# A change to a kernel

A Trainium2 kernel in Tile for eight cores. Each change is traced through the code before it is run; then its result is given, and at the end why.

## The inputs

From the reference program:

~~~python
D_MODEL = 1024
BATCH = 1
SEQ = 512
DEPTH = 2
CHUNK = 64
N_META = 16
WINDOW = 128
WINDOW_CHUNKS = WINDOW // CHUNK
HEAD_DIM = 64
ATTN_WIDTH = D_MODEL // 2
N_Q_HEADS = ATTN_WIDTH // HEAD_DIM
N_KV_HEADS = max(1, N_Q_HEADS // 4)
GQA_GROUP = N_Q_HEADS // N_KV_HEADS
KV_WIDTH = N_KV_HEADS * HEAD_DIM
ROPE_THETA = 10000.0
POOL_WIDTH = D_MODEL - ATTN_WIDTH
POOL_SIZES = (2, 4, 8, 16)
N_POOL_GROUPS = len(POOL_SIZES)
POOL_GROUP = POOL_WIDTH // N_POOL_GROUPS
IN_WIDTH = ATTN_WIDTH + 2 * KV_WIDTH + POOL_WIDTH
MIX_WIDTH = ATTN_WIDTH + POOL_WIDTH
D_FF = ((8 * D_MODEL // 3 + 127) // 128) * 128
CONV_WIDTH = 3
EPS = 1e-6
NEG_INF = -1e30
kernel_name = "hymba_swa_sink_pool_convffn"
_drawn_inputs = setup_float32
def setup_float32(seed: int = 0) -> dict:
    key = jax.random.key(0)
    ks = jax.random.split(key, 17)
    def nrm(k, shape, scale):
        return scale * jax.random.normal(k, shape, jnp.float32)
    return {
        "x": nrm(ks[0], (BATCH, SEQ, D_MODEL), 1.0),
        "meta_tokens": nrm(ks[1], (N_META, D_MODEL), 1.0),
        "attn_norm_g": 1.0 + nrm(ks[2], (DEPTH, D_MODEL), 0.02),
        "w_in": nrm(ks[3], (DEPTH, D_MODEL, IN_WIDTH), D_MODEL ** -0.5),
        "q_norm_g": 1.0 + nrm(ks[4], (DEPTH, HEAD_DIM), 0.02),
        "k_norm_g": 1.0 + nrm(ks[5], (DEPTH, HEAD_DIM), 0.02),
        "sinks": nrm(ks[6], (DEPTH, N_Q_HEADS), 0.5),
        "w_pool": nrm(ks[7], (DEPTH, N_POOL_GROUPS, POOL_GROUP, POOL_GROUP), POOL_GROUP ** -0.5),
        "pool_scale": 1.0 + nrm(ks[8], (DEPTH, POOL_WIDTH), 0.02),
        "w_out": nrm(ks[9], (DEPTH, MIX_WIDTH, D_MODEL), MIX_WIDTH ** -0.5),
        "ffn_norm_g": 1.0 + nrm(ks[10], (DEPTH, D_MODEL), 0.02),
        "w_gate": nrm(ks[11], (DEPTH, D_MODEL, D_FF), D_MODEL ** -0.5),
        "w_up": nrm(ks[12], (DEPTH, D_MODEL, D_FF), D_MODEL ** -0.5),
        "conv_w": nrm(ks[13], (DEPTH, CONV_WIDTH, D_FF), CONV_WIDTH ** -0.5),
        "conv_b": nrm(ks[14], (DEPTH, D_FF), 0.01),
        "w_down": nrm(ks[15], (DEPTH, D_FF, D_MODEL), D_FF ** -0.5),
    }
def setup_float32(seed=0):
    import zlib
    import numpy as np
    out = dict(_drawn_inputs(seed))
    spreads = {}
    factors = {'attn_norm_g': 3.397,
     'q_norm_g': 8.0,
     'k_norm_g': 8.0,
     'sinks': 8.0,
     'pool_scale': 3.806,
     'ffn_norm_g': 2.938,
     'conv_b': 8.0}
    for name, (base, spread) in spreads.items():
        noise = np.random.default_rng([zlib.crc32(name.encode()), seed]).standard_normal(out[name].shape)
        drawn = base * np.exp(spread * noise) if base else spread * noise
        out[name] = __import__('jax').numpy.asarray(drawn.astype(out[name].dtype))
    for name, factor in factors.items():
        out[name] = (out[name] * factor).astype(out[name].dtype)
    return out
def setup_inputs():
    return {k: jnp.asarray(v).astype(jnp.bfloat16) for k, v in setup_float32(0).items()}
~~~

## The kernel

This version passes the check below. Parts that the changes do not touch are left out, as marked.

~~~python
import numpy as np
import ml_dtypes
from concourse import mybir
import concourse.bass as bass
from concourse.replica_groups import PhysicalAddress, get_dma_mask_from_physical, logical_to_physical_core_id
F32 = mybir.dt.float32
BF = mybir.dt.bfloat16
ACT = mybir.ActivationFunctionType
ALU = mybir.AluOpType
AX = mybir.AxisListType
G8 = [list(range(8))]
CORES = ("core_a", "core_b", "hbm")
DEPTH, D, T, OWN, META, HID = 2, 1024, 80, 64, 16, 352
EPS = 1e-6
POOLS = (2, 4, 8, 16)
HT = (128, 128, 96)
def input_shard_spec():
    return {
        "x": (None, CORES, None),
        "w_gate": (None, None, CORES),
        "w_up": (None, None, CORES),
        "w_down": (None, CORES, None),
        "conv_w": (None, None, CORES),
        "conv_b": (None, CORES),
    }
# ... lines 26 to 31 left out
    mask = np.zeros((8, 1, 145), np.float32)
# ... lines 33 to 64 left out
    return sel.astype(bf), rope, amat.astype(bf), ahalo.astype(bf), mask.astype(bf), perm, blk.astype(bf), np.eye(128, dtype=np.float32)
def kernel(tc, ins, outs):
    nc = tc.nc
    out = outs[0]
    sel_t, rope_t, a_t, ah_t, mask_t, perm_t, blk_t, eye_t = [nc.inline_tensor(a, name=f"tab{i}") for i, a in enumerate(_tables())]
    eyeb_t = nc.inline_tensor(np.eye(128).astype(ml_dtypes.bfloat16), name="tabeyeb")
    import contextlib
    with contextlib.ExitStack() as es:
        cst = es.enter_context(tc.sbuf_pool(name="cst", bufs=1))
        wts = es.enter_context(tc.sbuf_pool(name="wts", bufs=1))
        wk = es.enter_context(tc.sbuf_pool(name="wk", bufs=2))
        wk1 = es.enter_context(tc.sbuf_pool(name="wk1", bufs=1))
        psp = es.enter_context(tc.psum_pool(name="psp", bufs=1))
        def ps(shape, dt=F32, *, bank):
            n = 1
            for s in shape[1:]:
                n *= s
            full = psp.tile([128, 512], F32, name=f"ps{bank}")
            ap = full[:] if dt == F32 else full[:].bitcast(dt)
            ap = ap[0:shape[0], 0:n]
            if len(shape) == 3:
                ap = ap.rearrange("p (a b) -> p a b", b=shape[2])
            elif len(shape) == 4:
                ap = ap.rearrange("p (a b c) -> p a b c", b=shape[2], c=shape[3])
            return ap
        mm = nc.tensor.matmul
        V, S, P = nc.vector, nc.scalar, nc.gpsimd
        ET = mybir.EngineType
        es.enter_context(tc.manual_schedule(engines={ET.PE, ET.Activation, ET.DVE, ET.SP}))
        SYNC = mybir.DependencyInfo(mybir.DependencyClass.Sync, mybir.DependencyReason.DATA)
        def after(dma, gate):
            tc.add_manual_dep(dma.ins, gate.ins.name, SYNC, reason="load order")
        def bc(ap, shape):
            return ap.to_broadcast(shape)
        xt = cst.tile([T, D], BF, name="xt")
        eyeb = cst.tile([128, 128], BF, name="eyeb")
        stg = cst.tile([4, 128], BF, name="stg")
        sks = cst.tile([2, 8], BF, name="sks")
        sta = cst.tile([16, 128], BF, name="sta")
        stb = cst.tile([48, 128], BF, name="stb")
        V.memset(stb[:], 0.0)
        nc.sync.dma_start(out=xt[0:64, :], in_=ins["x"][0])
        nc.sync.dma_start(out=xt[64:80, :], in_=ins["meta_tokens"][:, :])
        S.dma_start(out=eyeb[:], in_=eyeb_t[:, :])
        S.dma_start(out=sta[:], in_=ins["attn_norm_g"].rearrange("l (k p) -> (l k) p", p=128))
        S.dma_start(out=stg[2:4, 0:64], in_=ins["k_norm_g"][:, :])
        S.dma_start(out=stg[0:2, 0:64], in_=ins["q_norm_g"][:, :])
        S.dma_start(out=sks[:, 0:8], in_=ins["sinks"][:, :])
        pidP = nc.gpsimd.partition_id()
        W = []
        for l in range(DEPTH):
            W.append(dict(
                win=wts.tile([128, 8, 768], BF, name=f"win{l}"),
                wq=wts.tile([128, 8, 4, 2, 64], BF, name=f"wq{l}"),
                wout=wts.tile([128, 8, D], BF, name=f"wout{l}"),
                wpool=wts.tile([128, 4, 128], BF, name=f"wpool{l}"),
                wg=wts.tile([128, 8, 384], BF, name=f"wg{l}"),
                wu=wts.tile([128, 8, HID], BF, name=f"wu{l}"),
                wd=wts.tile([128, 3, D], BF, name=f"wd{l}"),
            ))
        rope = cst.tile([128, 2, T], F32, name="rope")
        amat = cst.tile([T, 4, T], BF, name="amat")
        ahal = cst.tile([16, 4, T], BF, name="ahal")
        mrow = cst.tile([1, 145], BF, name="mrow")
        perm = cst.tile([128, 128], F32, name="perm")
        blk = cst.tile([128, 128], BF, name="blk")
        eye = cst.tile([128, 128], F32, name="eye")
        sel = cst.tile([8, 5, 128], BF, name="sel")
        def ld_kv(l, ks):
            src = ins["w_in"][l].rearrange("(k p) c -> p k c", p=128)
            return nc.sync.dma_start(out=W[l]["win"][:, ks, 0:256], in_=src[:, ks, 512:768])
        def ld_u(l, ks):
            src = ins["w_in"][l].rearrange("(k p) c -> p k c", p=128)
            return nc.sync.dma_start(out=W[l]["win"][:, ks, 256:768], in_=src[:, ks, 768:1280])
        QT = []
        def ld_q(l, ks):
            src = ins["w_in"][l].rearrange("(k p) c -> p k c", p=128)
            i = len(QT)
            qt = wk1.tile([128, 4, 512], BF, name=f"qt{i}", tag=("xall0", "xall1", "ys0", "ys1")[i])
            QT.append(qt)
            return nc.sync.dma_start(out=qt[:], in_=src[:, ks, 0:512])
        def cp_q(l, half, eng):
            ks = slice(4 * half, 4 * half + 4)
            for a in range(2):
                dst = W[l]["wq"][:, ks, :, a, :]
                src = QT[2 * l + half][:, :, 256 * a:256 * a + 256].rearrange("p k (s d) -> p k s d", d=64)
                if eng is S:
                    S.activation(dst, src, ACT.Copy)
                else:
                    eng.tensor_copy(dst, src)
        def ld_wpool(l):
            return nc.sync.dma_start(out=W[l]["wpool"][:], in_=ins["w_pool"][l].rearrange("g c d -> c g d"))
        def ld_wout_hi(l):
            wo = ins["w_out"][l]
            return [nc.sync.dma_start(out=W[l]["wout"][:, k:k + 2, :], in_=wo[128 * k:128 * k + 256, :].rearrange("(k p) c -> p k c", p=128))
                    for k in (4, 6)]
        def ld_wout_lo(l, aa=(0, 1)):
            wo = ins["w_out"][l]
            return [nc.sync.dma_start(out=W[l]["wout"][64 * a:64 * a + 64, 0:4, :],
                                      in_=wo[256 * a:256 * a + 256, :].rearrange("(s d) c -> d s c", d=64)) for a in aa]
        def ld_gu(l):
            return [nc.sync.dma_start(out=W[l][n][:, :, 0:HID], in_=ins[s][l].rearrange("(k p) c -> p k c", p=128))
                    for n, s in (("wg", "w_gate"), ("wu", "w_up"))]
        def ld_d(l):
            return [nc.sync.dma_start(out=W[l]["wd"][:, 0:2, :], in_=ins["w_down"][l, 0:256, :].rearrange("(k p) c -> p k c", p=128)),
                    nc.sync.dma_start(out=W[l]["wd"][0:96, 2, :], in_=ins["w_down"][l, 256:352, :])]
        K0, K1 = slice(0, 4), slice(4, 8)
        S.preload_act_table_set("natural_log_exp_and_others")
# ... lines 173 to 177 left out
        P.dma_start(out=rope[:], in_=rope_t[bass.ds(pidP, 1)].rearrange("o p a t -> (o p) a t"))
        P.dma_start(out=perm[:], in_=perm_t[:, :])
        P.dma_start(out=blk[:], in_=blk_t[:, :])
        P.dma_start(out=mrow[:], in_=mask_t[bass.ds(pidP, 1)].rearrange("o p t -> (o p) t"))
        P.dma_start(out=sel[:], in_=sel_t[:, :, :])
        P.dma_start(out=amat[:], in_=a_t[bass.ds(pidP, 1)].rearrange("o p a t -> (o p) a t"))
        P.dma_start(out=ahal[:], in_=ah_t[bass.ds(pidP, 1)].rearrange("o p a t -> (o p) a t"))
        P.dma_start(out=stb[16:24, :], in_=ins["pool_scale"].rearrange("l (k p) -> (l k) p", p=128))
        P.dma_start(out=stb[0:16, :], in_=ins["ffn_norm_g"].rearrange("l (k p) -> (l k) p", p=128))
        for b in range(3):
            P.dma_start(out=stb[24 + 6 * b:30 + 6 * b, 0:HT[b]],
                        in_=ins["conv_w"].rearrange("l i h -> (l i) h")[:, 128 * b:128 * b + HT[b]])
            P.dma_start(out=stb[42 + 2 * b:44 + 2 * b, 0:HT[b]], in_=ins["conv_b"][:, 128 * b:128 * b + HT[b]])
        ones = cst.tile([128, 128], BF, name="ones")
        V.memset(ones[:], 1.0)
        onesd = cst.tile([128, 128], BF, name="onesd")
        V.memset(onesd[:], 1.0 / 128)
        pmx = cst.tile([128, T + 1], BF, name="pmx")
        V.memset(pmx[:], 0.0)
        gat = cst.tile([128, 3, 18], BF, name="gat")
        gat2 = cst.tile([128, 530], BF, name="gat2")
        V.memset(gat[:, :, 0:2], 0.0)
        wz = cst.tile([128, 512], BF, name="wz")
        V.memset(wz[:], 0.0)
        pidV = nc.vector.partition_id()
        kall = cst.tile([128, 9, 64], F32, name="kall")
        vall = cst.tile([64, 9, 128], BF, name="vall")
        uall = cst.tile([16, 9, 512], BF, name="uall")
# ... lines 206 to 208 left out
        def spin(n, bank):
            wp = ps([128, 512], bank=bank)
            for i in range(n):
                mm(wp, lhsT=wz[:, 0:128], rhs=wz[:], start=(i == 0), stop=(i == n - 1))
        spin(5, 0)
        h = wk.tile([128, 8, T], F32, name="h")
        xps = []
        for half in range(2):
            xp = ps([128, 4, T], BF, bank=1 + half)
            for k in range(4):
                kk = half * 4 + k
                nc.tensor.transpose(xp[:, k, :], xt[:, kk * 128:kk * 128 + 128], eyeb[0:T, 0:T])
            xps.append(xp)
        sap = ps([128, 16], BF, bank=3)
        nc.tensor.transpose(sap, sta[:], eyeb[0:16, 0:16])
        spin(4, 4)
        vec = cst.tile([128, 16], F32, name="vec")
        vgs = cst.tile([128, 6], F32, name="vgs")
        V.tensor_copy(vec[:], sap)
        V.tensor_copy(h[:, 0:4, :], xps[0])
        S.activation(h[:, 4:8, :], xps[1], ACT.Copy)
        qg = cst.tile([128, 2], F32, name="qg")
        snt = cst.tile([8, 2], BF, name="snt")
        vecb = cst.tile([128, 48], F32, name="vecb")
        def late_stg():
            V.tensor_copy(stg[:, 64:128], stg[:, 0:64])
            stp = ps([128, 6], BF, bank=6)
            nc.tensor.transpose(stp[:, 0:4], stg[:], eyeb[0:4, 0:4])
            nc.tensor.transpose(stp[0:8, 4:6], sks[:], eyeb[0:2, 0:2])
            V.tensor_copy(vgs[:, 0:4], stp[:, 0:4])
            V.tensor_copy(snt[:], stp[0:8, 4:6])
            V.tensor_scalar(qg[:], vgs[:, 0:2], 0.125, None, op0=ALU.mult)
        def late_vecb():
            sbp = ps([128, 48], BF, bank=2)
            nc.tensor.transpose(sbp, stb[:], eyeb[0:48, 0:48])
            V.tensor_copy(vecb[:], sbp)
        def norm_in(h, l, a, b, hg, hi, lo, sq, part):
            ks = slice(a, b)
            if part == 0:
                V.tensor_tensor(hg[:, ks, :], h[:, ks, :], bc(vec[:, 8 * l + a:8 * l + b].unsqueeze(2), [128, b - a, T]), ALU.mult)
                r = S.activation(hi[:, ks, :], hg[:, ks, :], ACT.Copy)
                S.activation(sq[:, ks, :], h[:, ks, :], ACT.Square)
                return r
            else:
                V.tensor_tensor(lo[:, ks, :], hg[:, ks, :], hi[:, ks, :], ALU.subtract)
        def rms_tiles():
            return (wk1.tile([128, 8, T], F32, name="hg"), wk1.tile([128, 8, T], BF, name="hi"),
                    wk1.tile([128, 8, T], BF, name="lo"), wk1.tile([128, 8, T], BF, name="sq"))
        hg, hi, lo, sq = rms_tiles()
        norm_in(h, 0, 0, 4, hg, hi, lo, sq, 0)
        hii = norm_in(h, 0, 4, 8, hg, hi, lo, sq, 0)
        norm_in(h, 0, 0, 4, hg, hi, lo, sq, 1)
        norm_in(h, 0, 4, 8, hg, hi, lo, sq, 1)
        cp_q(0, 0, V)
        d = ld_u(0, K0)
        after(d, hii)
        ld_u(0, K1)
        ld_wpool(0)
        def sinks_and_mask(l):
            sc = [ps([128, 2, 145], bank=6), ps([128, 307], bank=7)]
            sm = sc[1][:, 290:307]
            sc[1] = sc[1][:, 0:290].rearrange("p (a b) -> p a b", b=145)
            for a in range(2):
                for pr in range(2):
                    mm(sc[a][:, pr, 80:145], lhsT=ones[0:1, :], rhs=mrow[:, 80:145], start=(pr == 0), stop=False, skip_group_check=True)
                    mm(sc[a][:, pr, 144:145], lhsT=sel[:, 2 * a + pr, :], rhs=snt[:, l:l + 1], start=False, stop=True, skip_group_check=True)
            mm(sm[:, 16:17], lhsT=sel[:, 4, :], rhs=snt[:, l:l + 1], start=False, stop=True, skip_group_check=True)
            return sc, sm
        for l in range(DEPTH):
            w = W[l]
# ... lines 279 to 281 left out
            ms = ps([128, T], bank=1)
            def kmm(src, k, first, end):
                mm(kp, lhsT=w["win"][:, k, 0:128], rhs=src[:, k, :], start=first, stop=end)
            def qmm(src, k, first, end, ss=range(4)):
                for s in ss:
                    mm(qp[s // 2][:, s % 2, :], lhsT=w["wq"][:, k, s].rearrange("p a d -> p (a d)"), rhs=src[:, k, :],
                       start=(first and s % 2 == 0), stop=end, skip_group_check=True)
            vp = ps([T, 128], bank=4)
            up = ps([T, 512], bank=5)
            def vmm(k):
                mm(vp, lhsT=hi[:, k, :], rhs=w["win"][:, k, 128:256], start=(k == 0), stop=(k == 7))
            def umm(k):
                mm(up, lhsT=hi[:, k, :], rhs=w["win"][:, k, 256:768], start=(k == 0), stop=(k == 7))
            et = wk1.tile([128, T], BF, name="et")
            ks_ = wk1.tile([128, T], F32, name="ks")
            sqk = wk1.tile([128, T], BF, name="sqk")
            for k in range(4):
                kmm(hi, k, k == 0, False)
            if l == 0:
                for k in range(4):
                    kmm(lo, k, False, False)
            else:
                for k in range(4):
                    qmm(hi, k, k == 0, False)
# ... lines 306 to 311 left out
                    kmm(lo, k, False, False)
            for k in range(4, 8):
                kmm(lo, k, False, k == 7)
            for k in range(8):
                mm(ms, lhsT=ones[:], rhs=sq[:, k, :], start=(k == 0), stop=(k == 7))
            if l == 0:
                late_stg()
                for k in range(4):
                    qmm(hi, k, k == 0, False)
            S.activation(ks_[:], kp, ACT.Copy, scale=vgs[:, 2 + l:3 + l])
            S.activation(sqk[:], kp, ACT.Square)
            V.tensor_scalar(et[:], ms, EPS / D, EPS * EPS, op0=ALU.mult, op1=ALU.add)
            if l == 1:
                for k in range(4):
# ... lines 326 to 338 left out
            if l == 1:
                for k in range(4, 8):
                    vmm(k)
            else:
                for k in range(4):
                    qmm(lo, k, False, False)
            fk = wk1.tile([128, T], F32, name="fk")
            S.activation(fk[:], msk, ACT.Ln)
            S.activation(fk[:], fk[:], ACT.Exp, scale=-0.5)
            rt = wk1.tile([T, 1], F32, name="rt")
            S.activation(rt[:], mst, ACT.Ln, scale=1.0 / EPS)
            S.activation(rt[:], rt[:], ACT.Exp, scale=-0.5)
            t1k = wk1.tile([128, T], F32, name="t1k")
            t2k = wk1.tile([128, T], F32, name="t2k")
            kf = wk1.tile([128, 144], F32, name="kf")
            V.tensor_tensor(t1k[:], ks_[:], rope[:, 0, :], ALU.mult)
            if l == 0:
                cp_q(0, 1, V)
            V.tensor_tensor(t2k[:], rok, rope[:, 1, :], ALU.mult)
            V.tensor_tensor(t1k[:], t1k[:], t2k[:], ALU.add)
            kfi = V.tensor_tensor(kf[:, 0:80], t1k[:], fk[:], ALU.mult)
            if l == 0:
                for k in range(8):
# ... lines 362 to 367 left out
            qs = wk1.tile([128, 4, T], F32, name="qs")
            sqq = wk1.tile([128, 4, T], BF, name="sqq")
            t1 = wk1.tile([128, 4, T], F32, name="t1")
            t2 = wk1.tile([128, 4, T], F32, name="t2")
            fq = wk1.tile([128, 4, T], F32, name="fq")
            CP = (slice(0, 2), slice(2, 4))
# ... lines 374 to 394 left out
            us = wk1.tile([T, 512], BF, name="us")
            qf = wk1.tile([128, 4, 64], F32, name="qf")
            qm = wk1.tile([128, 4, META], F32, name="qm")
            vs = wk1.tile([T, 128], BF, name="vs")
# ... lines 399 to 405 left out
            with tc.collective(replica_groups=G8, shared_outs=[kall[:], vall[:], uall[:]], sems=3) as cc:
                ik = cc.remote_dma_broadcast_einops(kall[:, 1:9, :], kf[:, 0:64], remote_sem=cc.sems[2], repeat="R p f -> S p R f")
                cc.wait_inc(cc.sems[2], ik, acquire=[kall[:]])
                V.tensor_copy(kf[:, 80:144], kall[:, bass.ds(pidV, 1), :].squeeze(1))
                V.tensor_tensor(qm[:], t1[:, :, 64:80], fq[:, :, 64:80], ALU.mult)
                V.tensor_scalar(vs[:], vp, rt[:], None, op0=ALU.mult)
                iv = cc.remote_dma_broadcast_einops(vall[:, 1:9, :], vs[0:64, :], remote_sem=cc.sems[0], repeat="R p f -> S p R f")
                iu = cc.remote_dma_broadcast_einops(uall[:, 1:9, :], us[48:64, :], remote_sem=cc.sems[1], repeat="R p f -> S p R f")
                cc.wait_inc(cc.sems[0], iv, acquire=[vall[:]])
                cc.wait_inc(cc.sems[1], iu, acquire=[uall[:]])
            if l == 0:
                d = ld_wout_hi(0)
# ... lines 418 to 425 left out
            vpr = wk1.tile([64, 128], BF, name="vpr")
# ... lines 427 to 430 left out
            negm = wk1.tile([128, 5], F32, name="negm")
            for a in range(2):
                A = slice(64 * a, 64 * a + 64)
# ... lines 434 to 436 left out
            for a in range(2):
                A = slice(64 * a, 64 * a + 64)
                mm(sm[A, 0:16], lhsT=qm[A].rearrange("p s t -> p (s t)"), rhs=kf[A, 64:80], start=False, stop=True, skip_group_check=True)
            pj = wk1.tile([128, 4, 145], BF, name="pj")
            den = wk1.tile([128, 5], F32, name="den")
# ... lines 442 to 453 left out
            pds = wk1.tile([128, 4, T], BF, name="pds")
            mix = wk1.tile([128, 8, T], BF, name="mix")
            pt = [None, None]
            pt2 = [None, None]
            pts = wk1.tile([T, 5, 128], BF, name="pts")
            pts2 = wk1.tile([64, 4, 128], BF, name="pts2")
            pmn = wk1.tile([128, T], BF, name="pmn")
            OP = ((0, 4), (4, 6), (6, 8))
            def outp(hf, ks):
                a, b = OP[hf]
                for k in ks:
                    for m in range(a, b):
                        mm(ops[hf][:, m - a, :], lhsT=w["wout"][:, k, 128 * m:128 * m + 128], rhs=mix[:, k, :],
                           start=(k == 4 and m == a), stop=(k == 3), skip_group_check=True)
            def pv(a):
                A = slice(64 * a, 64 * a + 64)
                mm(opa[a][A, :, 0:64], lhsT=vs[:, A], rhs=pts[:, 2 * a:2 * a + 2, :], start=True, stop=False)
                mm(opa[a][A, :, 0:64], lhsT=vpr[:, A], rhs=pts2[:, 2 * a:2 * a + 2, :], start=False, stop=True)
            def nrm(j):
                a, i = j // 2, j % 2
                V.tensor_scalar(pj[:, j, 0:144], pj[:, j, 0:144], rcp[:, j:j + 1], None, op0=ALU.mult)
                if i == 0:
                    pt[a] = ps([T, 2 + a, 128], BF, bank=(1, 4)[a])
                    pt2[a] = ps([64, 2, 128], BF, bank=(2, 0)[a])
                nc.tensor.transpose(pt[a][:, i, :], pj[:, j, 0:80], eyeb[:])
                nc.tensor.transpose(pt2[a][:, i, :], pj[:, j, 80:144], eyeb[:])
            def pcopy(a):
                if a == 0:
                    S.activation(pts[:, 0:2, :], pt[a], ACT.Copy)
                else:
                    V.tensor_copy(pts[:, 2:5, :], pt[a])
                S.activation(pts2[:, 2 * a:2 * a + 2, :], pt2[a], ACT.Copy)
            rcp = wk1.tile([128, 5], F32, name="rcp")
            def rec(j):
                V.reciprocal(rcp[:, j:j + 1], den[:, j:j + 1])
# ... lines 489 to 511 left out
            for c in range(2):
                A = slice(64 * c, 64 * c + 64)
                mm(opa[c][A, :, 64:80], lhsT=vs[:, A], rhs=pts[:, 4, A], start=True, stop=True)
            V.tensor_copy(mix[0:64, 0:4, :], opa[0][0:64])
            S.activation(mix[64:128, 0:4, :], opa[1][64:128], ACT.Copy)
            outp(1, (4, 5, 6, 7))
            outp(2, (4, 5, 6, 7))
            h2 = wk1.tile([128, 8, T], F32, name="h2")
            for hf in range(3):
                outp(hf, (0, 1, 2, 3))
            sq2 = wk1.tile([128, 8, T], BF, name="sq2", tag="sq")
            hg2 = wk1.tile([128, 8, T], F32, name="hg2", tag="hg")
            ms2 = ps([128, T], bank=3)
            for hf, (a, b) in enumerate(OP):
                ks = slice(a, b)
                V.tensor_tensor(h2[:, ks, :], h[:, ks, :], ops[hf], ALU.add)
                S.activation(sq2[:, ks, :], h2[:, ks, :], ACT.Square)
                for k in range(a, b):
                    mm(ms2, lhsT=ones[:], rhs=sq2[:, k, :], start=(k == 0), stop=(k == 7))
            for hf in range(2):
                ks = slice(4 * hf, 4 * hf + 4)
                V.tensor_tensor(hg2[:, ks, :], h2[:, ks, :],
                                bc(vecb[:, 8 * l + 4 * hf:8 * l + 4 * hf + 4].unsqueeze(2), [128, 4, T]), ALU.mult)
            h = h2
            spin(6, 5)
            r2 = wk1.tile([128, T], F32, name="r2")
            S.activation(r2[:], ms2, ACT.Ln, bias=EPS, scale=1.0 / D)
            S.activation(r2[:], r2[:], ACT.Exp, scale=-0.5)
            S.preload_act_table_set("gelu_and_others")
            xh = [wk1.tile([128, 4, 64], BF, name=f"xh{i}") for i in range(2)]
            xm = wk1.tile([128, 8, META], BF, name="xm")
            xall = [wk1.tile([128, 8, 256], BF, name=f"xall{i}") for i in range(2)]
            for i in range(2):
                V.tensor_tensor(xh[i][:], hg2[:, 4 * i:4 * i + 4, 0:64], bc(r2[:, 0:64].unsqueeze(1), [128, 4, 64]), ALU.mult)
            xmi = V.tensor_tensor(xm[:], hg2[:, :, 64:80], bc(r2[:, 64:80].unsqueeze(1), [128, 8, META]), ALU.mult)
            with tc.collective(replica_groups=G8, shared_outs=[xall[0][:], xall[1][:]], sems=2) as cc:
                inc = [cc.remote_dma_broadcast_einops(xall[i][:], xh[i][:].rearrange("p k t -> p (k t)"), remote_sem=cc.sems[i],
                                                      repeat="R p f -> S p R f") for i in range(2)]
                for i in range(2):
                    cc.wait_inc(cc.sems[i], inc[i], acquire=[xall[i][:]])
            if not last:
                d = ld_d(0)
                after(d[0], xmi)
                ld_q(1, K0)
                ld_q(1, K1)
                ld_kv(1, K0)
                ld_kv(1, K1)
                ld_u(1, K0)
                ld_u(1, K1)
                ld_wpool(1)
                nc.sync.dma_start(out=eye[:], in_=eye_t[:, :])
            else:
                oall = [wts.tile([64, 8, 128 * n], BF, name=f"oall{i}", tag=("win0", "wg0", "wu0")[i]) for i, n in enumerate((4, 2, 2))]
                for o in oall:
                    P.memset(o[:].rearrange("p r f -> p (r f)").bitcast(F32), 0.0)
            PC = ((0, 4), (4, 6), (6, 8)) if last else ((0, 4), (4, 7), (7, 8))
            gps = [ps([128, 512], bank=i) for i in range(6)]
            def gmm(j, i):
                wt = w["wg"] if j < 3 else w["wu"]
                cs = slice(128 * (j % 3), 128 * (j % 3) + (64 if j == 5 else 128))
                xv = xall[i][:].rearrange("p r (k t) -> p k r t", k=4)
                for k in range(4):
                    first, end = i == 0 and k == 0, i == 1 and k == 3
                    if j == 5:
                        for c in range(2):
                            mm(gps[5][64 * c:64 * c + 64, 0:256], lhsT=wt[:, 4 * i + k, cs], rhs=xv[:, k, 4 * c:4 * c + 4], start=first, stop=end)
                    else:
                        mm(gps[j], lhsT=wt[:, 4 * i + k, cs], rhs=xv[:, k], start=first, stop=end)
            cw = lambda j, i: vecb[0:HT[j], 24 + 6 * j + 3 * l + i:25 + 6 * j + 3 * l + i]
            cb = lambda j: vecb[0:HT[j], 42 + 2 * j + l:43 + 2 * j + l]
            mps = ps([128, 6, META], bank=6)
            for j in range(3 if last else 6):
                wt = w["wg"] if j < 3 else w["wu"]
                n = HT[j % 3]
                cs = slice(128 * (j % 3), 128 * (j % 3) + n)
                for k in range(8):
                    mm(mps[0:n, j, :], lhsT=wt[:, k, cs], rhs=xm[:, k, :], start=(k == 0), stop=(k == 7))
            S.activation(gat[:, 0:2, 2:18], mps[:, 0:2, :], ACT.Copy)
            S.activation(gat[0:96, 2, 2:18], mps[0:96, 2, :], ACT.Copy)
            S.activation(gat2[0:96, 16:18], mps[0:96, 2, 14:16], ACT.Copy)
            S.activation(w["wg"][:, :, 352:384], w["wu"][:, :, 320:352], ACT.Copy)
            b2 = wk1.tile([128, 2, 2], F32, name="b2")
            for j in range(2):
                V.tensor_scalar(b2[:, j, :], gat[:, j, 16:18], cw(j, 0), None, op0=ALU.mult)
                V.scalar_tensor_tensor(b2[:, j, 0:1], gat[:, j, 17:18], cw(j, 1), b2[:, j, 0:1], op0=ALU.mult, op1=ALU.add)
            dg = wk1.tile([128, 3, 128], BF, name="dg")
            for j in (2,):
                n = HT[j]
                for i in range(3):
                    V.tensor_scalar(dg[0:n, i, 0:n], eyeb[0:n, 0:n], cw(j, i), None, op0=ALU.mult)
            hid = wk1.tile([128, 3, 528], BF, name="hid")
            if not last:
                cm = wk1.tile([128, 3, META], F32, name="cm")
                gm = wk1.tile([128, 3, META], F32, name="gm")
                for j in range(3):
                    n = HT[j]
                    V.tensor_scalar(cm[0:n, j, :], gat[0:n, j, 0:16], cw(j, 0), cb(j), op0=ALU.mult, op1=ALU.add)
                    V.scalar_tensor_tensor(cm[0:n, j, :], gat[0:n, j, 1:17], cw(j, 1), cm[0:n, j, :], op0=ALU.mult, op1=ALU.add)
                    V.scalar_tensor_tensor(cm[0:n, j, :], gat[0:n, j, 2:18], cw(j, 2), cm[0:n, j, :], op0=ALU.mult, op1=ALU.add)
                S.activation(gm[:, 0:2, :], cm[:, 0:2, :], ACT.Gelu)
                S.activation(gm[0:96, 2, :], cm[0:96, 2, :], ACT.Gelu)
                V.tensor_tensor(hid[:, 0:2, 0:16], gm[:, 0:2, :], mps[:, 3:5, :], ALU.mult)
                V.tensor_tensor(hid[0:96, 2, 0:16], gm[0:96, 2, :], mps[0:96, 5, :], ALU.mult)
                cp_q(1, 0, V)
                cp_q(1, 1, V)
            for j in range(6):
                gmm(j, 0)
                if j == 3 and not last:
                    ym = wk1.tile([128, 8, META], BF, name="ym")
                    ymr = wk1.tile([128, 8, 128], BF, name="ymr")
                    ymp = ps([128, 8, META], bank=7)
                    for m in range(8):
                        for jj in range(3):
                            n = HT[jj]
                            mm(ymp[:, m, :], lhsT=w["wd"][0:n, jj, 128 * m:128 * m + 128], rhs=hid[0:n, jj, 0:16], start=(jj == 0), stop=(jj == 2))
                    S.activation(ym[:], ymp, ACT.Copy)
                    with tc.collective(replica_groups=G8, shared_outs=[ymr[:]], sems=1) as cc:
                        im = cc.remote_dma_broadcast_einops(ymr[:], ym[:].rearrange("p m t -> p (m t)"), remote_sem=cc.sems[0], repeat="R p f -> S p R f")
                        cc.wait_inc(cc.sems[0], im, acquire=[ymr[:]])
            for j in range(3):
                gmm(j, 1)
            ge = [None] * 3
            c1 = [wk1.tile([128, 512], F32, name=f"c1{j}") for j in range(2)]
            cps = ps([128, 512], bank=6)
            def evac(j):
                if j < 2:
                    S.activation(c1[j][:], gps[j], ACT.Copy, scale=cw(j, 2))
                else:
                    return S.activation(gat2[0:96, 18:530], gps[2][0:96, :], ACT.Copy)
            def gelu(j):
                n = HT[j]
                ge[j] = wk.tile([128, 512], BF, name="ge")
                src = c1[j][0:n, :] if j < 2 else cps[0:n, :]
                S.activation(ge[j][0:n, :], src, ACT.Gelu, bias=cb(j))
            def pconv(j):
                n = HT[j]
                for i in range(3):
                    mm(cps[0:n, :], lhsT=dg[0:n, i, 0:n], rhs=gat2[0:n, 16 + i:528 + i], start=(i == 0), stop=(i == 2))
            def vconv(j):
                V.scalar_tensor_tensor(c1[j][:, 1:512], gps[j][:, 0:511], cw(j, 1), c1[j][:, 1:512], op0=ALU.mult, op1=ALU.add)
                V.scalar_tensor_tensor(c1[j][:, 2:512], gps[j][:, 0:510], cw(j, 0), c1[j][:, 2:512], op0=ALU.mult, op1=ALU.add)
                V.tensor_tensor(c1[j][:, 0:2], c1[j][:, 0:2], b2[:, j, :], ALU.add)
            def hmul(j, part=0):
                if j < 2:
                    V.tensor_tensor(hid[:, j, 16:528], ge[j][:], gps[3 + j], ALU.mult)
                elif part == 0:
                    V.tensor_tensor(hid[64:96, 2, 16:528], ge[2][64:96, :], gps[2][96:128, :], ALU.mult)
                else:
                    for c in range(2):
                        V.tensor_tensor(hid[0:64, 2, 16 + 256 * c:272 + 256 * c], ge[2][0:64, 256 * c:256 * c + 256],
                                        gps[5][64 * c:64 * c + 64, 0:256], ALU.mult)
            evac(0)
            evac(1)
            g2i = evac(2)
            if not last:
                d = ld_wout_hi(1)
                after(d[0], g2i)
                ld_wout_lo(1, (0,))
            vconv(0)
            gmm(3, 1)
# ... lines 672 to 683 left out
            if not last:
                h3 = wk.tile([128, 8, T], F32, name="h")
                ysm = wk1.tile([128, 128], F32, name="ysm")
            ys = [wk1.tile([128, 8, b - a, 64], BF, name=f"ys{i}" if i == 0 else f"ys{i}_{l}", tag=f"ys{i}") for i, (a, b) in enumerate(PC)]
            yr = [wk1.tile([128, 8, 64 * (b - a)], BF, name=f"yr{i}_{l}", tag=f"yr{i}") for i, (a, b) in enumerate(PC)]
            yps = {}
            def dmm(m, js):
                if m not in yps:
                    yps[m] = ps([128, 512], bank=(0, 1, 7, 2, 3, 4, 5)[m])
                for j in js:
                    n = HT[j]
                    mm(yps[m], lhsT=w["wd"][0:n, j, 128 * m:128 * m + 128], rhs=hid[0:n, j, 16:528], start=(j == 0), stop=(j == 2))
            def yev(m):
                i = [q for q, (a, b) in enumerate(PC) if a <= m < b][0]
                dst = ys[i][:, :, m - PC[i][0], :]
                src = yps[m].rearrange("p (s t) -> p s t", t=64)
                if m == 7:
                    S.activation(dst[:, 0:4], src[:, 0:4], ACT.Copy)
                    V.tensor_copy(dst[:, 4:8], src[:, 4:8])
                elif m % 2 == 0:
                    S.activation(dst, src, ACT.Copy)
                else:
                    V.tensor_copy(dst, src)
            for m in range(4):
                dmm(m, (0,))
# ... lines 709 to 716 left out
            for c in range(2):
# ... lines 718 to 722 left out
                if c == 0:
                    S.activation(dst, y7.rearrange("p (s t) -> p s t", t=64), ACT.Copy)
                else:
                    V.tensor_copy(dst, y7.rearrange("p (s t) -> p s t", t=64))
            so = [y[:] for y in yr]
            with tc.collective(replica_groups=G8, shared_outs=so, sems=len(so)) as cc:
                inc = []
                def rs_send(i):
                    inc.append(cc.remote_dma_broadcast_einops(yr[i][:], ys[i][:].rearrange("p s m t -> p s (m t)"), remote_sem=cc.sems[i],
                                                              rearrange="R p S f -> S p R f"))
                def rs_wait(i):
                    cc.wait_inc(cc.sems[i], inc[i], acquire=[yr[i][:]])
                rs_send(0)
                rs_send(1)
# ... lines 737 to 740 left out
            if not last:
                hg, hi, lo, sq = rms_tiles()
                def hsum(i):
                    a, b = PC[i]
                    sump = ps([128, b - a, 64], bank=(5, 4, 1)[i])
                    for r in range(8):
                        mm(sump, lhsT=eyeb[:], rhs=yr[i][:, r, :].rearrange("p (m t) -> p m t", t=64), start=(r == 0), stop=(r == 7))
                    V.tensor_tensor(h3[:, a:b, 0:64], h[:, a:b, 0:64], sump, ALU.add)
                def hnorm(i, part):
                    return norm_in(h3, 1, PC[i][0], PC[i][1], hg, hi, lo, sq, part)
                V.tensor_reduce(ysm[:], ymr[:].rearrange("p r f -> p f r"), AX.X, ALU.add)
                V.tensor_tensor(h3[:, :, 64:80], h[:, :, 64:80], ysm[:].rearrange("p (m t) -> p m t", t=META), ALU.add)
                sc, sm = sinks_and_mask(1)
                hsum(0)
# ... lines 755 to 765 left out
            else:
                fin = []
                fm = []
                def fsum(i):
                    a, b = PC[i]
                    sump = ps([128, b - a, 64], bank=1 + i)
                    for r in range(8):
                        mm(sump, lhsT=eyeb[:], rhs=yr[i][:, r, :].rearrange("p (m t) -> p m t", t=64), start=(r == 0), stop=(r == 7))
                    fm.append(wk1.tile([128, b - a, 64], BF, name=f"fm{i}"))
                    V.tensor_tensor(fm[i][:], h[:, a:b, 0:64], sump, ALU.add)
                def ftr(i):
                    a, b = PC[i]
                    ft = ps([64, b - a, 128], BF, bank=4 + i)
                    for m in range(b - a):
                        nc.tensor.transpose(ft[:, m, :], fm[i][:, m, :], eyeb[:])
                    fin.append(wk1.tile([64, 128 * (b - a)], BF, name=f"fin{i}"))
                    S.activation(fin[i][:].rearrange("p (a b) -> p a b", b=128), ft, ACT.Copy)
                fsum(0)
                ftr(0)
                fsum(1)
                fsum(2)
                ftr(1)
                ftr(2)
                with tc.collective(replica_groups=G8, shared_outs=[o[:] for o in oall], sems=3) as cc:
                    for arm in tc.SwitchCoreId([ET.Pool], n=128):
                        rank = arm.logical % 8
                        phys = [logical_to_physical_core_id(arm.logical - rank + r, arm.node_id_4) for r in range(8)]
                        mask = [get_dma_mask_from_physical(p, phys[0]) for p in phys]
                        root = PhysicalAddress.from_phys(phys[0], node_id=arm.node_id_4)
                        for i in range(3):
                            cc.remote_dma(oall[i][:, rank, :], fin[i][:], remote_sem=cc.sems[i], pid=root.pnc, routing_id=root.rid,
                                          dma_engine_mask=mask[rank])
                        if rank == 0:
                            for i in range(3):
                                cc.wait_inc(cc.sems[i], sum(m.bit_count() for m in mask), acquire=[oall[i][:]])
                for q, (a, b) in enumerate(PC):
                    nc.sync.dma_start(out=out[0][:, 128 * a:128 * b].rearrange("(r p) f -> p r f", p=64), in_=oall[q][:])
~~~

## The check

Each version is built for the chip and then run in the instruction-level simulator with its race detector on. The run must end, and the outputs must be finite and agree with the reference within bounds. A version can fail by a data race, a semaphore race, a deadlock, NaN or inf, wrong values, a read of memory that it has not written, or a refusal by the build. The simulator fills memory that was never written with NaN and refuses most reads of bytes that still belong to an earlier tile. Tile gives a tile its slot at its first write; tiles of one tag take their slots in the order in which the code first writes them, while other ready work may be reordered; a deadlock over slots is found when the kernel is built.

## Change 1, to the kernel above

~~~diff
--- before.py
+++ after.py
@@ -128,7 +128,6 @@
         mrow = cst.tile([1, 145], BF, name="mrow")
         perm = cst.tile([128, 128], F32, name="perm")
         blk = cst.tile([128, 128], BF, name="blk")
-        eye = cst.tile([128, 128], F32, name="eye")
         sel = cst.tile([8, 5, 128], BF, name="sel")
         def ld_kv(l, ks):
             src = ins["w_in"][l].rearrange("(k p) c -> p k c", p=128)
@@ -148,10 +147,10 @@
             for a in range(2):
                 dst = W[l]["wq"][:, ks, :, a, :]
                 src = QT[2 * l + half][:, :, 256 * a:256 * a + 256].rearrange("p k (s d) -> p k s d", d=64)
-                if eng is S:
+                if eng is S or eng is None and a == 1:
                     S.activation(dst, src, ACT.Copy)
                 else:
-                    eng.tensor_copy(dst, src)
+                    V.tensor_copy(dst, src)
         def ld_wpool(l):
             return nc.sync.dma_start(out=W[l]["wpool"][:], in_=ins["w_pool"][l].rearrange("g c d -> c g d"))
         def ld_wout_hi(l):
@@ -230,11 +229,13 @@
         qg = cst.tile([128, 2], F32, name="qg")
         snt = cst.tile([8, 2], BF, name="snt")
         vecb = cst.tile([128, 48], F32, name="vecb")
-        def late_stg():
+        def late_stg0():
             V.tensor_copy(stg[:, 64:128], stg[:, 0:64])
             stp = ps([128, 6], BF, bank=6)
             nc.tensor.transpose(stp[:, 0:4], stg[:], eyeb[0:4, 0:4])
             nc.tensor.transpose(stp[0:8, 4:6], sks[:], eyeb[0:2, 0:2])
+            return stp
+        def late_stg1(stp):
             V.tensor_copy(vgs[:, 0:4], stp[:, 0:4])
             V.tensor_copy(snt[:], stp[0:8, 4:6])
             V.tensor_scalar(qg[:], vgs[:, 0:2], 0.125, None, op0=ALU.mult)
@@ -257,9 +258,11 @@
         hg, hi, lo, sq = rms_tiles()
         norm_in(h, 0, 0, 4, hg, hi, lo, sq, 0)
         hii = norm_in(h, 0, 4, 8, hg, hi, lo, sq, 0)
+        stp = late_stg0()
         norm_in(h, 0, 0, 4, hg, hi, lo, sq, 1)
+        late_stg1(stp)
         norm_in(h, 0, 4, 8, hg, hi, lo, sq, 1)
-        cp_q(0, 0, V)
+        cp_q(0, 0, None)
         d = ld_u(0, K0)
         after(d, hii)
         ld_u(0, K1)
@@ -315,7 +318,6 @@
             for k in range(8):
                 mm(ms, lhsT=ones[:], rhs=sq[:, k, :], start=(k == 0), stop=(k == 7))
             if l == 0:
-                late_stg()
                 for k in range(4):
                     qmm(hi, k, k == 0, False)
             S.activation(ks_[:], kp, ACT.Copy, scale=vgs[:, 2 + l:3 + l])
@@ -559,7 +561,6 @@
                 ld_u(1, K0)
                 ld_u(1, K1)
                 ld_wpool(1)
-                nc.sync.dma_start(out=eye[:], in_=eye_t[:, :])
             else:
                 oall = [wts.tile([64, 8, 128 * n], BF, name=f"oall{i}", tag=("win0", "wg0", "wu0")[i]) for i, n in enumerate((4, 2, 2))]
                 for o in oall:
@@ -594,11 +595,6 @@
             for j in range(2):
                 V.tensor_scalar(b2[:, j, :], gat[:, j, 16:18], cw(j, 0), None, op0=ALU.mult)
                 V.scalar_tensor_tensor(b2[:, j, 0:1], gat[:, j, 17:18], cw(j, 1), b2[:, j, 0:1], op0=ALU.mult, op1=ALU.add)
-            dg = wk1.tile([128, 3, 128], BF, name="dg")
-            for j in (2,):
-                n = HT[j]
-                for i in range(3):
-                    V.tensor_scalar(dg[0:n, i, 0:n], eyeb[0:n, 0:n], cw(j, i), None, op0=ALU.mult)
             hid = wk1.tile([128, 3, 528], BF, name="hid")
             if not last:
                 cm = wk1.tile([128, 3, META], F32, name="cm")
@@ -628,25 +624,30 @@
                     with tc.collective(replica_groups=G8, shared_outs=[ymr[:]], sems=1) as cc:
                         im = cc.remote_dma_broadcast_einops(ymr[:], ym[:].rearrange("p m t -> p (m t)"), remote_sem=cc.sems[0], repeat="R p f -> S p R f")
                         cc.wait_inc(cc.sems[0], im, acquire=[ymr[:]])
-            for j in range(3):
+            for j in (0, 2, 1):
                 gmm(j, 1)
             ge = [None] * 3
             c1 = [wk1.tile([128, 512], F32, name=f"c1{j}") for j in range(2)]
-            cps = ps([128, 512], bank=6)
+            c2 = wk1.tile([128, 512], F32, name="c2", tag="hg")
+            c2t = wk1.tile([128, 512], F32, name="c2t")
             def evac(j):
                 if j < 2:
                     S.activation(c1[j][:], gps[j], ACT.Copy, scale=cw(j, 2))
                 else:
-                    return S.activation(gat2[0:96, 18:530], gps[2][0:96, :], ACT.Copy)
+                    r = S.activation(gat2[0:96, 18:530], gps[2][0:96, :], ACT.Copy)
+                    S.activation(c2[0:96, :], gps[2][0:96, :], ACT.Copy, scale=cw(2, 2))
+                    return r
             def gelu(j):
                 n = HT[j]
                 ge[j] = wk.tile([128, 512], BF, name="ge")
-                src = c1[j][0:n, :] if j < 2 else cps[0:n, :]
+                src = c1[j][0:n, :] if j < 2 else c2[0:n, :]
                 S.activation(ge[j][0:n, :], src, ACT.Gelu, bias=cb(j))
             def pconv(j):
                 n = HT[j]
-                for i in range(3):
-                    mm(cps[0:n, :], lhsT=dg[0:n, i, 0:n], rhs=gat2[0:n, 16 + i:528 + i], start=(i == 0), stop=(i == 2))
+                P.tensor_scalar(c2t[0:n, :], gat2[0:n, 17:529], cw(j, 1), None, op0=ALU.mult)
+                P.tensor_tensor(c2[0:n, :], c2[0:n, :], c2t[0:n, :], ALU.add)
+                P.tensor_scalar(c2t[0:n, :], gat2[0:n, 16:528], cw(j, 0), None, op0=ALU.mult)
+                P.tensor_tensor(c2[0:n, :], c2[0:n, :], c2t[0:n, :], ALU.add)
             def vconv(j):
                 V.scalar_tensor_tensor(c1[j][:, 1:512], gps[j][:, 0:511], cw(j, 1), c1[j][:, 1:512], op0=ALU.mult, op1=ALU.add)
                 V.scalar_tensor_tensor(c1[j][:, 2:512], gps[j][:, 0:510], cw(j, 0), c1[j][:, 2:512], op0=ALU.mult, op1=ALU.add)
@@ -661,8 +662,8 @@
                         V.tensor_tensor(hid[0:64, 2, 16 + 256 * c:272 + 256 * c], ge[2][0:64, 256 * c:256 * c + 256],
                                         gps[5][64 * c:64 * c + 64, 0:256], ALU.mult)
             evac(0)
+            g2i = evac(2)
             evac(1)
-            g2i = evac(2)
             if not last:
                 d = ld_wout_hi(1)
                 after(d[0], g2i)
@@ -771,14 +772,14 @@
                     sump = ps([128, b - a, 64], bank=1 + i)
                     for r in range(8):
                         mm(sump, lhsT=eyeb[:], rhs=yr[i][:, r, :].rearrange("p (m t) -> p m t", t=64), start=(r == 0), stop=(r == 7))
-                    fm.append(wk1.tile([128, b - a, 64], BF, name=f"fm{i}"))
+                    fm.append(wk1.tile([128, b - a, 64], BF, name=f"fm{i}", tag=("qf", "vpr", "vs")[i]))
                     V.tensor_tensor(fm[i][:], h[:, a:b, 0:64], sump, ALU.add)
                 def ftr(i):
                     a, b = PC[i]
                     ft = ps([64, b - a, 128], BF, bank=4 + i)
                     for m in range(b - a):
                         nc.tensor.transpose(ft[:, m, :], fm[i][:, m, :], eyeb[:])
-                    fin.append(wk1.tile([64, 128 * (b - a)], BF, name=f"fin{i}"))
+                    fin.append(wk1.tile([64, 128 * (b - a)], BF, name=f"fin{i}", tag=("us", "pds", "mix")[i]))
                     S.activation(fin[i][:].rearrange("p (a b) -> p a b", b=128), ft, ACT.Copy)
                 fsum(0)
                 ftr(0)
@@ -787,16 +788,18 @@
                 ftr(1)
                 ftr(2)
                 with tc.collective(replica_groups=G8, shared_outs=[o[:] for o in oall], sems=3) as cc:
-                    for arm in tc.SwitchCoreId([ET.Pool], n=128):
-                        rank = arm.logical % 8
-                        phys = [logical_to_physical_core_id(arm.logical - rank + r, arm.node_id_4) for r in range(8)]
-                        mask = [get_dma_mask_from_physical(p, phys[0]) for p in phys]
-                        root = PhysicalAddress.from_phys(phys[0], node_id=arm.node_id_4)
-                        for i in range(3):
-                            cc.remote_dma(oall[i][:, rank, :], fin[i][:], remote_sem=cc.sems[i], pid=root.pnc, routing_id=root.rid,
-                                          dma_engine_mask=mask[rank])
-                        if rank == 0:
-                            for i in range(3):
-                                cc.wait_inc(cc.sems[i], sum(m.bit_count() for m in mask), acquire=[oall[i][:]])
-                for q, (a, b) in enumerate(PC):
-                    nc.sync.dma_start(out=out[0][:, 128 * a:128 * b].rearrange("(r p) f -> p r f", p=64), in_=oall[q][:])
+                    for pieces in ((0,), (1, 2)):
+                        for arm in tc.SwitchCoreId([ET.Pool], n=128):
+                            rank = arm.logical % 8
+                            phys = [logical_to_physical_core_id(arm.logical - rank + r, arm.node_id_4) for r in range(8)]
+                            mask = [get_dma_mask_from_physical(p, phys[0]) for p in phys]
+                            root = PhysicalAddress.from_phys(phys[0], node_id=arm.node_id_4)
+                            for i in pieces:
+                                cc.remote_dma(oall[i][:, rank, :], fin[i][:], remote_sem=cc.sems[i], pid=root.pnc, routing_id=root.rid,
+                                              dma_engine_mask=mask[rank])
+                            if rank == 0:
+                                for i in pieces:
+                                    cc.wait_inc(cc.sems[i], sum(m.bit_count() for m in mask), acquire=[oall[i][:]])
+                        for q in pieces:
+                            a, b = PC[q]
+                            nc.sync.dma_start(out=out[0][:, 128 * a:128 * b].rearrange("(r p) f -> p r f", p=64), in_=oall[q][:])
~~~

### Trace

1. Hunks in order.
 - `eye` tile (cst, 512 bytes a partition) and its DMA are removed.
 - `cp_q` accepts `None`: a=0 on V, a=1 on S.
 - `late_stg` is split into `late_stg0`/`late_stg1` (bank 6, `stg`, `sks`, `vgs`, `snt`, `qg`) and moved before the layer loop.
 - `cp_q(0, 0, None)` replaces V.
 - `dg` is removed.
 - `gmm(j,1)` runs in order 0, 2, 1; `cps` (bank 6) goes; `c2` (tag `hg`) and `c2t` come; `evac(2)` gains a second activation; `gelu(2)` reads `c2`; `pconv` becomes four Pool instructions.
 - `evac(2)` precedes `evac(1)`.
 - `fm` takes tags qf, vpr, vs; `fin` takes us, pds, mix.
 - The last collective runs two switches, with the output DMAs inside the `with`.

2. `eye`. Does any printed line read it? Transposes use `eyeb`, `fsum` uses `eyeb`, `rok` multiplies with `rope`. No printed line names `eye` besides the removed ones. `eye_t` remains as an unread inline tensor. The omitted lines cannot be inspected.

3. `cp_q`. Precedence: `eng is S or (eng is None and a == 1)`. For `None`: a=0 takes `V.tensor_copy`, a=1 takes `S.activation`. The destinations are `wq[:, 0:4, :, 0, :]` and `wq[:, 0:4, :, 1, :]`, disjoint, together the same bytes as before. The operand is a partition dim and three free dims (4, 4, 64), within the 4-D layout. The source `QT[0]` is made by an `ld_q` in an omitted line, as it already had to be for the old call. `S` and `V` are program-ordered, and the S copy waits only for a load; the SP load it waits for precedes `ld_u(0, K0)`, the one gated on `hii`. No loop.

4. `late_stg0`. Is bank 6 free at that point? Earlier banks are 0 (spin), 1 and 2 (`xps`), 3 (`sap`), 4 (spin). Bank 6 is not yet used. Could `kp` or `qp` (left out) lie in bank 6? In layer 1, `sinks_and_mask(1)` takes banks 6 and 7 before the layer-1 body, and `sc` stays live through the scores, so `kp` and `qp` cannot lie there without clobbering.
 The next taker at layer 0 is `sinks_and_mask(0)`, which reads `snt` and so comes after.

5. The same hunk, data. `stg[0:4, 0:64]` is filled by two S DMAs, and V copies the other half; `sks` is filled whole. PE writes `stp[:, 0:4]` and `stp[0:8, 4:6]`. Both are two-byte transposes; the Trainium skill's PSUM page says that such a transpose writes pairs as 4-byte words and is exact where runs are even and start on a 4-byte boundary. Counts are 4 and 2, byte offsets 0 and 8, so all land. V reads exactly these. Engine order: V copy of `stg`, PE transposes, V `norm_in` part 1, V `late_stg1`. PE waits on V once, then V on PE; no cycle. `vgs` is written before `S.activation(ks_[:], kp, ..., scale=vgs[...])`, and earlier than before the change.

6. `dg` and `pconv`. Is the arithmetic the same? Old: Σ cw(2,i)·gat2[16+i : 528+i]. New: `evac(2)` writes c2 = cw(2,2)·gps[2][0:96], the term i=2 without the bf16 rounding; then cw(2,1)·gat2[17:529], then cw(2,0)·gat2[16:528]. First token: gat2[17], gat2[16], the two last meta columns, written by `S.activation(gat2[0:96, 16:18], ...)`. A middle token t=255 reads gat2[272] and gat2[271], tokens 254 and 253. Last t=511: gat2[528], gat2[527], inside the 530 columns. `gelu(2)` adds `cb(2)` as before. The sums agree.

7. Operands of the new Pool instructions. `c2`, `c2t`, `gat2` and `vecb` are all SBUF; GpSimd cannot reach PSUM and none of these is PSUM. The scalar `cw(2, i)` is a [96,1] fp32 column. gat2 at element 17 is 2-byte aligned for bf16. Each Q7 core works on its own 16 partitions and no instruction here moves partitions, so the GpSimd page's warning about consecutive Pool instructions reading another core's partitions does not bite. Data waits are Tile's: Pool is not among the `manual_schedule` engines, but it follows dependencies: S writes c2 and gat2, Pool reads, S `gelu(2)` reads.

8. Tag `hg`, one buffer. First writes in order: hg(l0), hg2(l0), c2(l0), hg by `hnorm`, hg2(l1), c2(l1). The last printed read of hg2 is `xm` on V, before the FFN matmuls that feed `evac(2)`. c2's last read is `gelu(2)`, on which `hmul(2)` and so `dmm` and the reduction depend, before the new hg. Size 2048 into a 2560-byte slot. Is there a slot cycle? S at `evac(2)` waits for V's `xm`, already issued ahead; none.

9. Could Pool block itself? A Pool wait for `ymr` or `xall` needs sends that depend on `ym` or `xh`, on no core's `pconv` of the same layer. `rs_send` needs `hid`, hence `pconv`, but only in the forward direction. `oall` memsets need the layer-0 weights, long read. Nothing closes a circle. The `ge` rotation (two buffers) keeps its order; only the last writer of `gelu(2)`'s input changes from PE to Pool.

10. `gmm` order. Each of banks 0, 2 and 1 is its own group: `first` only at i=0,k=0 and `end` at i=1,k=3. PE order 0, 2, 1 matches S order `evac(0)`, `evac(2)`, `evac(1)`. `vconv(0)` needs only bank 0. `g2i` still names the gat2 activation. Bank 2 is read by S twice and by V in `hmul(2)`; Tile serialises engines on a bank. Bank 6 now goes from `mps` to whatever omitted lines take next, with one tenant fewer.

11. Tags for `fm` and `fin`. Bytes: fm 512, 256, 256 into 1024 (qf), 256 (vpr), 256 (vs). fin 1024, 512, 512 into 1024 (us), 640 (pds), 1280 (mix). All fit. vpr is [64,128] and fm1 has 128 partitions; the slot reserves its bytes on all partitions. Earlier tenants: qf is used in scores, vpr and vs in `pv`, us in pooling and `iu`, mix in `outp`, all before the FFN in layer 1. `vs` and `us` were already rewritten in layer 1 after their layer-0 broadcasts, so those reads are released. Space falls: minus 512, 768, 1024 and 2048, plus 2048 for `c2t`.

12. Final collective. Trip `(0,)`: each core sends `fin[0]` to the root on sems[0]; rank 0 waits Σ bit_count on sems[0] with acquire of oall[0]; SP then copies oall[0] out. Trip `(1, 2)`: the same on sems[1] and sems[2]. Can another core's faster second trip satisfy the first wait? It increments sems[1] and [2], never [0]. Each semaphore has eight senders and one wait for their whole sum.

13. Reading a shared output inside the `with`: does something order SP's read after the arrival? The wait carries `acquire=[oall[i][:]]` on Pool, and the DMA follows the switch; an `If` block is one scheduling unit. `V.tensor_copy(kf[:, 80:144], kall[...])` reads a shared output inside a collective after its acquire, so leaving the `with` is not what licenses a read, though there the acquire stands outside an arm. Other ranks read their own memset zeros. The second switch writes other tiles than the DMA in flight reads. `fin[1]` and `fin[2]` are ready without any Pool work, so the first switch holds nothing back that it needs.

14. Weighing. No printed line gives a certain fault. The riskiest new access is SP's read of `oall[0]` inside the collective between two switches, closed by the `cc.wait_inc(... acquire=[oall[i][:]])` in the rank-0 arm. Second is `c2` in the `hg` slot, closed by `xm` being its predecessor's last reader. The remaining doubt is an `eye` or `cps` use in omitted lines and the builder's treatment of two switches in one collective. The forecast is a pass.

Verdict before the run: it passes the check (chance of passing: 77 in 100).

### Result

The version passed the check.

## Why change 1 passed

A near version deadlocked:

~~~text
concourse.bass_interp.DeadlockException: Deadlock detected!
Tile c2t_817 (needed by I-832, InstTensorScalarPtr from kernel.py::649) is waiting for a slot of tag 'h2' of pool 'wk1' (bufs=1); all of that tag's slots are held by h2_569.
Tile ps2_877 (needed by I-878, InstMatmult from kernel.py::698) is waiting for a slot of tag 'ps2' (without tag= or offset=, a tile's tag is its name) of pool 'psp' (bufs=1); all of that tag's slots are held by ps2_660.
If the tiles on a line above must be live at the same time, raise bufs= for their tag or give some of them another tag.
[cut]
~~~

From that version to this one:

~~~diff
--- before.py
+++ after.py
@@ -129,5 +129,4 @@
         perm = cst.tile([128, 128], F32, name="perm")
         blk = cst.tile([128, 128], BF, name="blk")
-        eye = cst.tile([128, 128], F32, name="eye")
         sel = cst.tile([8, 5, 128], BF, name="sel")
         def ld_kv(l, ks):
@@ -563,5 +562,4 @@
                 ld_u(1, K1)
                 ld_wpool(1)
-                nc.sync.dma_start(out=eye[:], in_=eye_t[:, :])
             else:
                 oall = [wts.tile([64, 8, 128 * n], BF, name=f"oall{i}", tag=("win0", "wg0", "wu0")[i]) for i, n in enumerate((4, 2, 2))]
@@ -632,5 +630,5 @@
             c1 = [wk1.tile([128, 512], F32, name=f"c1{j}") for j in range(2)]
             c2 = wk1.tile([128, 512], F32, name="c2", tag="hg")
-            c2t = wk1.tile([128, 512], F32, name="c2t", tag="h2")
+            c2t = wk1.tile([128, 512], F32, name="c2t")
             def evac(j):
                 if j < 2:
@@ -775,5 +773,5 @@
                     for r in range(8):
                         mm(sump, lhsT=eyeb[:], rhs=yr[i][:, r, :].rearrange("p (m t) -> p m t", t=64), start=(r == 0), stop=(r == 7))
-                    fm.append(wk1.tile([128, b - a, 64], BF, name=f"fm{i}"))
+                    fm.append(wk1.tile([128, b - a, 64], BF, name=f"fm{i}", tag=("qf", "vpr", "vs")[i]))
                     V.tensor_tensor(fm[i][:], h[:, a:b, 0:64], sump, ALU.add)
                 def ftr(i):
@@ -782,5 +780,5 @@
                     for m in range(b - a):
                         nc.tensor.transpose(ft[:, m, :], fm[i][:, m, :], eyeb[:])
-                    fin.append(wk1.tile([64, 128 * (b - a)], BF, name=f"fin{i}"))
+                    fin.append(wk1.tile([64, 128 * (b - a)], BF, name=f"fin{i}", tag=("us", "pds", "mix")[i]))
                     S.activation(fin[i][:].rearrange("p (a b) -> p a b", b=128), ft, ACT.Copy)
                 fsum(0)
~~~

The easiest place to break was scratch for the Pool convolution borrowing the slot of a tile that is still live. After `h = h2`, h2 carries the residual through the whole feed-forward part. It is last read in `V.tensor_tensor(h3[:, a:b, 0:64], h[:, a:b, 0:64], sump, ALU.add)`, or by `fsum` in the last layer.

That sum needs `yr`, hence `ys`, `hid`, `ge[2]`, `c2`, and so `c2t`. With `tag="h2"` and bufs=1, the first write of `c2t` waits for h2's release, and the release waits for `c2t`. The message names this: c2t_817, needed by I-832, waits while h2_569 holds the slot. The ps2 line is likely a knock-on: `gps[2]` keeps bank 2 until `hmul(2)`, which needs `ge[2]`.

Here `c2t = wk1.tile([128, 512], F32, name="c2t")` has its own tag, so its first write waits for no live tile of another name. `c2` may share `hg`, because the last read of `hg2` is the one making `xm`, before the matmuls that feed `evac(2)`. The message shows h2 holding the only slot of its tag; that it holds it until its last reader follows from a tile being released only after all its accesses. A build deadlock leaves no program to reach a chip.

The trace in hindsight. Step 8 decided most: it follows the `hg` slot to `xm`. Nothing weighs the h2 lifetime; step 11 gives `c2t` its own 2048 bytes only as space. Step 4 is false in "without clobbering": a second live ps6 tile would wait for the slot. Step 9's "A Pool wait for `ymr` or `xall`" is not to be looked for at `cc.wait_inc` itself, which executes nothing by default. Step 13 is false in "The wait carries `acquire=[oall[i][:]]` on Pool": SP's read of `oall` waits, after the join, for the largest total over the arms. Its "without any Pool work" is too wide: `fin` needs `yr`, hence `pconv` on Pool, though that work comes before the first switch. Steps 2, 3 and 4 rested partly on left-out lines. The pass settles the `eye` and `cps` doubts and the two switches in one collective, in the simulator only.

To carry over. When a scratch tile is given another tile's tag in a bufs=1 pool, find that tile's last reader under every alias (here `h = h2`) and check that this reader does not depend on the scratch tile.
